# A change to a kernel

A Trainium2 kernel in Tile for eight cores. Each change is traced through the code before it is run; then its result is given, and at the end why.

## The inputs

From the reference program:

~~~python
D_MODEL = 1024
BATCH = 1
SEQ = 256
DEPTH = 1
RWKV_HEADS = 8
RWKV_HEAD_DIM = 64
RWKV_WIDTH = RWKV_HEADS * RWKV_HEAD_DIM
DECAY_LORA = 64
ICLR_LORA = 64
GATE_LORA = 128
ATTN_HEADS = 8
ATTN_HEAD_DIM = 64
ATTN_WIDTH = ATTN_HEADS * ATTN_HEAD_DIM
MOBA_BLOCK = 256
MOBA_TOP_K = 3
Q_CHUNK = 128
POOL_WINDOWS = (2, 4, 8, 16)
POOL_GROUPS = 4
POOL_GROUP_DIM = 128
POOL_WIDTH = POOL_GROUPS * POOL_GROUP_DIM
N_BRANCH = 3
D_FF = 4 * D_MODEL
RMS_EPS = 1e-6
GN_EPS = 64e-5
NEG_INF = -1e30
RWKV_IN = 3 * RWKV_WIDTH + DECAY_LORA + ICLR_LORA + GATE_LORA
ATTN_IN = 3 * ATTN_WIDTH
GATE_IN = N_BRANCH * D_MODEL
N_IN = RWKV_IN + ATTN_IN + POOL_WIDTH + GATE_IN
kernel_name = 'hybrid_rwkv7_moba_pool_gated_block'
_drawn_inputs = setup_float32
def setup_float32(seed: int = 0) -> dict:
    key = jax.random.key(0)
    ks = jax.random.split(key, 24)
    L, D, W = DEPTH, D_MODEL, RWKV_WIDTH
    nrm = lambda k, s: jax.random.normal(k, s, jnp.float32)
    return {
        'x': nrm(ks[0], (BATCH, SEQ, D)),
        'norm1_g': 1.0 + 0.05 * nrm(ks[1], (L, D)),
        'w_in': nrm(ks[2], (L, D, N_IN)) * D ** -0.5,
        'shift_mu': jax.random.uniform(ks[3], (L, RWKV_IN), jnp.float32),
        'w0': jax.random.uniform(ks[4], (L, W), jnp.float32, minval=-6.0, maxval=-1.0),
        'w_up': nrm(ks[5], (L, DECAY_LORA, W)) * 0.5 * DECAY_LORA ** -0.5,
        'a0': 0.5 * nrm(ks[6], (L, W)),
        'a_up': nrm(ks[7], (L, ICLR_LORA, W)) * 0.5 * ICLR_LORA ** -0.5,
        'g_up': nrm(ks[8], (L, GATE_LORA, W)) * GATE_LORA ** -0.5,
        'k_k': 0.85 + 0.05 * nrm(ks[9], (L, W)),
        'k_a': 1.0 + 0.05 * nrm(ks[10], (L, W)),
        'r_k': 0.1 * nrm(ks[11], (L, RWKV_HEADS, RWKV_HEAD_DIM)),
        'lnx_g': 1.0 + 0.05 * nrm(ks[12], (L, W)),
        'lnx_b': 0.01 * nrm(ks[13], (L, W)),
        'qn_g': 1.0 + 0.05 * nrm(ks[14], (L, ATTN_HEAD_DIM)),
        'kn_g': 1.0 + 0.05 * nrm(ks[15], (L, ATTN_HEAD_DIM)),
        'pool_w': nrm(ks[16], (L, POOL_GROUPS, POOL_GROUP_DIM, POOL_GROUP_DIM)) * POOL_GROUP_DIM ** -0.5,
        'pool_scale': 1.0 + 0.1 * nrm(ks[17], (L, POOL_WIDTH)),
        'w_branch': nrm(ks[18], (L, N_BRANCH, W, D)) * W ** -0.5,
        'w_out': nrm(ks[19], (L, D, D)) * D ** -0.5,
        'norm2_g': 1.0 + 0.05 * nrm(ks[20], (L, D)),
        'w_ff1': nrm(ks[21], (L, D, D_FF)) * D ** -0.5,
        'w_ff2': nrm(ks[22], (L, D_FF, D)) * D_FF ** -0.5,
    }
def setup_float32(seed=0):
    import zlib
    import numpy as np
    out = dict(_drawn_inputs(seed))
    spreads = {}
    factors = {'w_up': 8.0,
     'k_k': 17.884,
     'k_a': 3.54,
     'lnx_g': 4.091,
     'lnx_b': 30.041,
     'qn_g': 8.0,
     'kn_g': 8.0}
    for name, (base, spread) in spreads.items():
        noise = np.random.default_rng([zlib.crc32(name.encode()), seed]).standard_normal(out[name].shape)
        drawn = base * np.exp(spread * noise) if base else spread * noise
        out[name] = __import__('jax').numpy.asarray(drawn.astype(out[name].dtype))
    for name, factor in factors.items():
        out[name] = (out[name] * factor).astype(out[name].dtype)
    return out
def setup_inputs():
    return {k: jnp.asarray(v).astype(jnp.bfloat16) for k, v in setup_float32(0).items()}
~~~

## The kernel

This version passes the check below. Parts that the changes do not touch are left out, as marked.

~~~python
import math
import ml_dtypes
import numpy as np
from concourse import bass, mybir
BF = mybir.dt.bfloat16
F32 = mybir.dt.float32
ALU = mybir.AluOpType
ACT = mybir.ActivationFunctionType
AX = mybir.AxisListType
ENG = mybir.EngineType
G8 = [list(range(8))]
MESH = ("core_a", "core_b", "hbm")
T, D = 256, 1024
C_DECAY = math.exp(-0.5)
def input_shard_spec():
    return {
# ... lines 17 to 19 left out
        "w_up": (None, None, MESH), "a_up": (None, None, MESH), "g_up": (None, None, MESH),
# ... lines 21 to 27 left out
def _tables():
# ... lines 29 to 31 left out
    for c in range(8):
        slope = 2.0 ** (-8.0 * (c + 1) / 8)
        w = (2, 4, 8, 16)[c // 2]
        for b, (tb, sb) in enumerate(((0, 0), (1, 0), (1, 1))):
            t, s = tb * 128 + p, sb * 128 + f
            tab[c, :, b * 128:(b + 1) * 128] = np.where(s <= t, -slope * (t - s), -1e30)
        for b, (sb, tb) in enumerate(((0, 0), (0, 1), (1, 1))):
            s, t = sb * 128 + p, tb * 128 + f
            band = ((s <= t) & (s > t - w)) / np.minimum(t + 1, w)
            tab[c, :, 384 + b * 128:384 + (b + 1) * 128] = band - (s == t)
    return tab.astype(ml_dtypes.bfloat16)
def _masks():
    p = np.arange(128)[:, None]
    f = np.arange(128)[None, :]
    bd = (p // 32) == (f // 32)
    su, sl, iu = p < f, p > f, p <= f
    cen = np.zeros((128, 64))
# ... lines 49 to 68 stand in the diff
                assert step() is not None
            continue
        credit += gap
# ... lines 72 to 81 stand in the diff
        with tc.manual_schedule(engines={ENG.PE, ENG.Activation, ENG.DVE, ENG.SP}):
            _body(tc, nc, ins, outs, sb, pp)
def _body(tc, nc, ins, outs, sb, pp):
    out = outs[0]
    V, S, P, TE, SY = nc.vector, nc.scalar, nc.gpsimd, nc.tensor, nc.sync
    tab_d = nc.inline_tensor(_tables(), name="tab")
    msk_d = nc.inline_tensor(_masks(), name="msk")
    mm = TE.matmul
    def st(name, shape, dt=BF):
        return sb.tile(shape, dt, name=name)
# ... lines 92 to 98 stand in the diff
                                           **({"rearrange": pat} if pat.startswith("R p S") else {"repeat": pat}))
            cc.wait_inc(cc.sems[0], 16, acquire=[dst])
    prA = st("prA", [16, 128])
    prB = st("prB", [16, 128])
    prC = st("prC", [16, 128])
    warm = st("warm", [128, 1], F32)
    V.memset(warm[:], 0.0)
    V.memset(prB[:], 0.0)
    V.memset(prC[:], 0.0)
    x = ins["x"][0]
    xa = [st(f"xa{h}", [128, 1024]) for h in range(2)]
    for h in range(2):
        SY.dma_start(out=xa[h][:], in_=x[h * 128:(h + 1) * 128, :])
    msk = st("msk", [128, 832])
    ident = msk[:, 0:128]
    mu = ins["shift_mu"][0]
    S.dma_start(out=ident, in_=msk_d[:, 0:128])
    S.dma_start(out=prA[8:10, :], in_=mu[1536:1792].rearrange("(a b) -> a b", a=2))
    pid = SY.partition_id()
    win = ins["w_in"][0].rearrange("(k p) c -> p k c", p=128)
    SY.dma_start(out=prA[0:8, :], in_=ins["norm1_g"][0].rearrange("(k p) -> k p", k=8))
    w_lora = st("w_lora", [128, 8, 256])
# ... lines 121 to 144 stand in the diff
    SY.dma_start(out=w_p[:], in_=win[:, :, bass.ds((pid // 2) * 128 + 3328, 128)])
    w_g = [st(f"w_g{n}", [128, 8, 128]) for n in range(3)]
    for n in range(3):
        SY.dma_start(out=w_g[n][:], in_=win[:, :, bass.ds(pid * 128 + 3840 + n * 1024, 128)])
    wbr = ins["w_branch"][0]
    wb_ap = st("wb_ap", [128, 8, 128])
    wb_r = st("wb_r", [64, 8, 128])
    SY.dma_start(out=wb_ap[0:64], in_=wbr[1].rearrange("(r p) c -> p r c", p=64))
    SY.dma_start(out=wb_ap[64:128], in_=wbr[2].rearrange("(r p) c -> p r c", p=64))
    SY.dma_start(out=wb_r[:], in_=wbr[0].rearrange("(r p) c -> p r c", p=64))
    xs = st("xs", [128, 2, 128])
    SY.dma_start(out=xs[:], in_=x.rearrange("(h p) d -> p h d", p=128)[:, :, bass.ds(pid * 128, 128)])
    w_o = st("w_o", [128, 8, 128])
    SY.dma_start(out=w_o[:], in_=ins["w_out"][0].rearrange("(r p) c -> p r c", p=128))
    w_f1 = st("w_f1", [128, 8, 512])
    SY.dma_start(out=w_f1[:], in_=ins["w_ff1"][0].rearrange("(r p) c -> p r c", p=128))
    w_f2 = st("w_f2", [128, 4, 1024])
    SY.dma_start(out=w_f2[:], in_=ins["w_ff2"][0].rearrange("(j p) c -> p j c", p=128))
    S.activation(out=warm[:], in_=warm[:], func=ACT.Exp)
    ones = st("ones", [128, 256])
    V.memset(ones[:], 1.0)
    mhalf = st("mhalf", [128, 4], F32)
    V.memset(mhalf[:], -0.5)
    xnT = st("xnT", [128, 8, 256])
    ssq = st("ssq", [128, 4], F32)
    rstd = st("rstd", [128, 2], F32)
    junk = st("junk", [128, 512])
    junk2 = st("junk2", [128, 512])
    xn = [st(f"xn{h}", [128, 1024]) for h in range(2)]
    pfA = st("pfA", [128, 16], F32)
# ... lines 175 to 187 stand in the diff
            prow(prC, row, ins[n][0], P)
        prow(prC, 0, ins["r_k"][0, 0], P)
        prow(prC, 3, ins["pool_scale"][0], P, lo=64)
        prow(prC, 4, ins["norm2_g"][0], P, n=128)
        for i, n in enumerate(("lnx_g", "lnx_b")):
# ... lines 193 to 215 stand in the diff
            mm(t_[:], lhsT=w[:, k, lo:lo + n], rhs=xnT[:, k, :], start=(k == 0), stop=(k == 7))
            if k % step == step - 1:
                yield 107 * step
    def proj(t_, w, lo, n):
        for _ in proj_steps(t_, w, lo, n):
            pass
    def shift_mix(m, p_, n, om, muc):
        S.activation(out=m[:], in_=p_[:], func=ACT.Copy, scale=om)
        V.scalar_tensor_tensor(out=m[:, 1:256], in0=p_[:, 0:255], scalar=muc, in1=m[:, 1:256], op0=ALU.mult, op1=ALU.add)
    hB = st("hB", [64, 8], F32)
    dB = st("dB", [64, 8], F32)
    hC = st("hC", [128, 8], F32)
    rkc = st("rkc", [64, 1])
    R = {}
    yap = st("yap", [128, 256])
    yapg = st("yapg", [128, 8, 256])
    gates = [st(f"gate{n}", [128, 256]) for n in range(3)]
    m12 = st("m12", [128, 256])
    id2 = st("id2", [128, 128])
    g1l = st("g1l", [128, 2, 64])
    g2l = st("g2l", [128, 2, 64])
    r_ = st("r_", [64, 256])
    k2 = st("k2", [64, 256])
    v_ = st("v_", [64, 256])
    vc = st("vc", [128, 2, 64])
    h2 = (slice(0, 128), slice(128, 256))
    def rwkv():
        p_wa = ps("p_wa", [128, 256])
        proj(p_wa, w_lora, 0, 128)
        ppB = fs("ppB", [128, 7], BF)
        xwa = st("xwa", [128, 256])
        shift_mix(xwa, p_wa, 128, omA[:, 0:1], pfA[:, 8:9])
        p_k = ps("p_k", [64, 256])
        proj(p_k, w_k, 0, 64)
        TE.transpose(out=ppB[:], in_=prB[0:7, :], identity=ident[0:7, 0:7])
        S.activation(out=xwa[0:64, :], in_=xwa[0:64, :], func=ACT.Tanh)
        V.tensor_copy(out=hB[:, 0:7], in_=ppB[0:64, :])
        V.tensor_scalar(out=dB[:, 0:2], in0=hB[:, 0:2], scalar1=0.5, scalar2=None, op0=ALU.mult)
        V.tensor_scalar(out=dB[:, 2:5], in0=hB[:, 2:5], scalar1=-1.0, scalar2=1.0, op0=ALU.mult, op1=ALU.add)
        V.tensor_scalar(out=dB[:, 5:6], in0=hB[:, 5:6], scalar1=-1.0, scalar2=None, op0=ALU.mult)
        V.tensor_scalar(out=dB[:, 6:7], in0=hB[:, 6:7], scalar1=0.5, scalar2=None, op0=ALU.mult)
        V.tensor_scalar(out=dB[:, 7:8], in0=hB[:, 6:7], scalar1=-0.5, scalar2=1.0, op0=ALU.mult, op1=ALU.add)
        za = ps("za", [64, 256])
        mm(za[:], lhsT=w_up[64:128, :], rhs=xwa[64:128, :], start=True, stop=True)
        zw = ps("zw", [64, 256])
        mm(zw[:], lhsT=w_up[0:64, :], rhs=xwa[0:64, :], start=True, stop=True)
        k_ = st("k_", [64, 256])
        S.activation(out=k_[:], in_=p_k[:], func=ACT.Copy, scale=dB[:, 3:4])
        V.scalar_tensor_tensor(out=k_[:, 1:256], in0=p_k[:, 0:255], scalar=hB[:, 3:4], in1=k_[:, 1:256],
                               op0=ALU.mult, op1=ALU.add)
        thw = st("thw", [64, 256], F32)
        S.activation(out=thw[:], in_=zw[:], func=ACT.Tanh, scale=0.5, bias=dB[:, 0:1])
        tha = st("tha", [64, 256])
        S.activation(out=tha[:], in_=za[:], func=ACT.Tanh, scale=0.5, bias=dB[:, 1:2])
        ksq = st("ksq", [64, 256])
        S.activation(out=ksq[:], in_=k_[:], func=ACT.Square, scale=hB[:, 5:6])
        cs = st("cs", [64, 256], F32)
        V.tensor_tensor_scan(out=cs[:], data0=thw[:], data1=ones[0:64, :], initial=0.0, op0=ALU.add, op1=ALU.add)
        p_r = ps("p_r", [64, 256])
        proj(p_r, w_r, 0, 64)
        eb = st("eb", [64, 2], F32)
        V.tensor_scalar(out=eb[:, 0:1], in0=cs[:, 127:128], scalar1=0.5 * C_DECAY, scalar2=None, op0=ALU.mult)
        V.tensor_scalar(out=eb[:, 1:2], in0=cs[:, 127:128], scalar1=-0.5 * C_DECAY, scalar2=None, op0=ALU.mult)
        av = st("av", [64, 256])
        P.tensor_scalar(out=av[:], in0=tha[:], scalar1=0.5, scalar2=0.5, op0=ALU.mult, op1=ALU.add)
# ... lines 281 to 286 stand in the diff
        ep = st("ep", [64, 257])
        V.memset(ep[:, 0:1], 0.0)
        en = st("en", [64, 256])
        S.activation(out=ep[:, 1:257], in_=cs[:], func=ACT.Exp, scale=-0.5 * C_DECAY, bias=eb[:, 0:1])
        S.activation(out=en[:], in_=cs[:], func=ACT.Exp, scale=0.5 * C_DECAY, bias=eb[:, 1:2])
        kr2 = st("kr2", [128, 2], F32)
        V.tensor_scalar(out=kr2[:], in0=kn2[:], scalar1=1e-24, scalar2=None, op0=ALU.max)
        V.reciprocal(out=kr2[:], in_=kr2[:])
        kdg = st("kdg", [128, 2, 128])
        for b in range(2):
# ... lines 297 to 302 stand in the diff
        p_v = ps("p_v", [64, 256])
        proj(p_v, w_v, 0, 64)
        ar = st("ar", [64, 2, 256])
        bk = st("bk", [64, 2, 256])
        V.scalar_tensor_tensor(out=ar[:, 0, :], in0=k_[:], scalar=dB[:, 5:6], in1=ep[:, 0:256], op0=ALU.mult,
                               op1=ALU.mult)
# ... lines 309 to 315 stand in the diff
        for c in range(2):
            t_ = ps(f"pmn{c}", [128, 2, 128])
            mm(t_[:, 0, :], lhsT=b_t[:, h2[c]], rhs=a_t[:, h2[c]], start=True, stop=True)
            mm(t_[:, 1, :], lhsT=a_t[:, h2[c]], rhs=b_t[:, h2[c]], start=True, stop=True)
            pmn.append(t_)
        for c in range(2):
            MN[c] = st(f"MN0_{c}", [128, 2, 128])
            V.tensor_tensor(out=MN[c][:], in0=pmn[c][:], in1=msk[:, 128:384].rearrange("p (b f) -> p b f", b=2),
                            op=ALU.mult)
            Y[c] = st(f"Y0_{c}", [128, 128])
            V.tensor_tensor(out=Y[c][:], in0=MN[c][:, 0, :], in1=ident, op=ALU.add)
        yield 400
        def square(j, c):
            t_ = ps(f"psq{j}_{c}", [128, 2, 128])
            m, n = MN[c][:, 0, :], MN[c][:, 1, :]
            mm(t_[:, 1, :], lhsT=m, rhs=n, start=True, stop=True)
            nw = st(f"MN{j}_{c}", [128, 2, 128])
            if j < 4:
                mm(t_[:, 0, :], lhsT=n, rhs=m, start=True, stop=True)
                S.activation(out=nw[:], in_=t_[:], func=ACT.Copy)
            else:
                S.activation(out=nw[:, 1, :], in_=t_[:, 1, :], func=ACT.Copy)
            MN[c] = nw
        def grow(j, c):
            t_ = ps(f"pY{j}_{c}", [128, 128])
            mm(t_[:], lhsT=MN[c][:, 1, :], rhs=Y[c][:], start=True, stop=True)
            nw = st(f"Y{j}_{c}", [128, 128])
            V.tensor_tensor(out=nw[:], in0=t_[:], in1=Y[c][:], op=ALU.add)
            Y[c] = nw
        square(1, 0)
        square(1, 1)
        for c in range(2):
            No[c] = st(f"No{c}", [128, 128])
            V.tensor_tensor(out=No[c][:], in0=pmn[c][:, 1, :], in1=msk[:, 384:512], op=ALU.mult)
        V.scalar_tensor_tensor(out=r_[:, 1:256], in0=p_r[:, 0:255], scalar=hB[:, 2:3], in1=r_[:, 1:256], op0=ALU.mult,
# ... lines 351 to 364 stand in the diff
        for c in range(2):
            old = MN[c]
            square(3, c)
# ... lines 368 to 374 stand in the diff
        t_ = ps("pak0", [128, 2, 128])
        mm(t_[:], lhsT=k_t[:, h2[0]], rhs=ar[:, :, h2[0]], start=True, stop=True)
        V.tensor_tensor(out=akq[0][:], in0=t_[:], in1=msk[:, 512:768].rearrange("p (b f) -> p b f", b=2), op=ALU.mult)
        for c in range(2):
            old = MN[c]
            square(4, c)
# ... lines 381 to 387 stand in the diff
        S.activation(out=vc[:], in_=pvc[:], func=ACT.Copy)
        grow(4, 0)
        grow(4, 1)
        wv0 = st("wv0", [128, 64])
        pw0 = ps("pw0", [128, 64])
        mm(pw0[:], lhsT=akq[0][:, 0, :], rhs=vc[:, 0, :], start=True, stop=True)
        S.activation(out=wv0[:], in_=pw0[:], func=ACT.Copy)
# ... lines 395 to 401 stand in the diff
            mm(t_[:, 0, :], lhsT=Y[c][:], rhs=No[c][:], start=True, stop=True)
            mm(t_[:, 1, :], lhsT=No[c][:], rhs=Y[c][:], start=True, stop=True)
            g_ = st(f"GG{c}", [128, 2, 128])
            S.activation(out=g_[:], in_=t_[:], func=ACT.Copy)
            GG.append(g_)
        gmat(0)
        pt0 = ps("pt0", [128, 64])
        mm(pt0[:], lhsT=Y[0][:], rhs=wv0[:], start=True, stop=True)
        tv0 = st("tv0", [128, 64])
# ... lines 411 to 417 stand in the diff
        pt1 = ps("pt1", [128, 64])
        mm(pt1[:], lhsT=GG[0][:, 1, :], rhs=tv0[:], start=True, stop=True)
        S.activation(out=G2T[:], in_=pG2[:], func=ACT.Copy)
        tv1 = st("tv1", [128, 64])
        V.tensor_tensor(out=tv1[:], in0=pt1[:], in1=tv0[:], op=ALU.add)
        V.tensor_tensor(out=GI1[:], in0=GG[1][:, 1, :], in1=ident, op=ALU.add)
        qb = st("qb", [128, 2, 128])
        pqb = ps("pqb", [128, 2, 128])
# ... lines 426 to 432 stand in the diff
        mm(pt2[:], lhsT=G2T[:], rhs=tv1[:], start=True, stop=True)
        u0 = st("u0", [128, 64])
        V.tensor_tensor(out=u0[:], in0=pt2[:], in1=tv1[:], op=ALU.add)
        pS1 = ps("pS1", [128, 128])
        mm(pS1[:], lhsT=GG[1][:, 0, :], rhs=GG[1][:, 1, :], start=True, stop=True)
        S1 = st("S1", [128, 128])
        V.tensor_tensor(out=S1[:], in0=pS1[:], in1=GI1[:], op=ALU.add)
        off = st("off", [128, 4, 128])
        poff = ps("poff", [128, 4, 128])
        mm(poff[:, 0:2, :], lhsT=k_t[:, h2[0]], rhs=ar[:, :, h2[1]], start=True, stop=True)
        mm(poff[:, 2:4, :], lhsT=b_t[:, h2[0]], rhs=ar[:, :, h2[1]], start=True, stop=True)
        S.activation(out=off[:], in_=poff[:], func=ACT.Copy)
# ... lines 445 to 447 left out
        R["yrg"] = [st(f"yrg{h}", [64, 8, 128]) for h in range(2)]
        def norm_a(c):
            osq = st(f"osq{c}", [128, 64])
            S.activation(out=osq[:], in_=po[c][:], func=ACT.Square, scale=0.125, accum_out=ov[:, c:c + 1])
            V.tensor_scalar(out=ov[:, c:c + 1], in0=ov[:, c:c + 1], scalar1=64e-5, scalar2=None, op0=ALU.add)
            P.tensor_tensor(out=ov[:, c:c + 1], in0=ov[:, c:c + 1], in1=mhalf[:, 0:1], op=ALU.pow)
        def norm_b(c):
            y1 = st(f"y1_{c}", [128, 64])
            V.scalar_tensor_tensor(out=y1[:], in0=po[c][:], scalar=ov[:, c:c + 1], in1=g1l[:, c, :], op0=ALU.mult,
                                   op1=ALU.mult)
            pyr = ps(f"pyr{c}", [64, 128])
            mm(pyr[:], lhsT=g2l[:, c, :], rhs=ident, start=True, stop=False)
            mm(pyr[:], lhsT=y1[:], rhs=ident, start=False, stop=True)
# ... lines 461 to 467 stand in the diff
        mm(pw1[:], lhsT=akq[1][:, 0, :], rhs=vc[:, 1, :], start=True, stop=False)
        mm(pw1[:], lhsT=off[:, 0, :], rhs=vc[:, 0, :], start=False, stop=False)
        mm(pw1[:], lhsT=off[:, 2, :], rhs=u0[:], start=False, stop=True)
        Z1 = st("Z1", [128, 128])
        S.activation(out=Z1[:], in_=pZ[:], func=ACT.Copy)
        wv1 = st("wv1", [128, 64])
        V.tensor_copy(out=wv1[:], in_=pw1[:])
        po[1] = ps("po1", [128, 64])
# ... lines 476 to 482 stand in the diff
        V.tensor_copy(out=tv3[:], in_=pt3[:])
        yield "g2l"
        norm_b(0)
        pt4 = ps("pt4", [128, 64])
# ... lines 487 to 498 stand in the diff
        xg = st("xg", [128, 256])
        shift_mix(xg, p_xg, 128, omA[:, 1:2], pfA[:, 9:10])
        yield 50
        S.activation(out=xg[:], in_=xg[:], func=ACT.Tanh, scale=0.5)
        yield 50
        V.tensor_scalar(out=xg[:], in0=xg[:], scalar1=0.5, scalar2=0.5, op0=ALU.mult, op1=ALU.add)
        ppC = fs("ppC", [128, 5], BF)
        TE.transpose(out=ppC[:], in_=prC[0:5, :], identity=ident[0:5, 0:5])
        V.tensor_copy(out=hC[:, 0:5], in_=ppC[:])
        V.tensor_copy(out=rkc[:], in_=ppC[0:64, 0:1])
        V.tensor_scalar(out=hC[:, 5:6], in0=hC[:, 4:5], scalar1=0.5, scalar2=None, op0=ALU.mult)
        V.tensor_scalar(out=id2[:], in0=ident, scalar1=2.0, scalar2=None, op0=ALU.mult)
        yield 100
        pg = fs("pg", [128, 2, 64])
        for b in range(2):
            mm(pg[:, b, :], lhsT=xg[:, h2[b]], rhs=g_up[:], start=True, stop=True)
        yield 100
        gt_ = st("gt_", [128, 2, 64])
# ... lines 517 to 523 stand in the diff
        pbo = fs("pbo", [128, 2])
        pvt = fs("pvt", [128, 2, 64], BF)
        for b in range(2):
            TE.transpose(out=pvt[:, b, :], in_=v_[:, h2[b]], identity=ident[0:64, 0:64])
            mm(pbo[:, b:b + 1], lhsT=rk[:, h2[b]], rhs=rkc[:], start=True, stop=True)
        yield 150
        bo = st("bo", [128, 2], F32)
        V.tensor_copy(out=bo[:], in_=pbo[:])
        for b in range(2):
            V.scalar_tensor_tensor(out=g2l[:, b, :], in0=pvt[:, b, :], scalar=bo[:, b:b + 1], in1=lnx[:, 1, :],
                                   op0=ALU.mult, op1=ALU.add)
        V.tensor_tensor(out=g2l[:], in0=g2l[:], in1=gt_[:], op=ALU.mult)
        R["g2l"] = True
    def attention():
        ptok = fs("ptok", [128, 2, 192])
# ... lines 539 to 546 stand in the diff
        qj = st("qj", [128, 64])
        for h in range(2):
            for i in range(2):
                S.activation(out=qj[:], in_=ptok[:, h, i * 64:(i + 1) * 64], func=ACT.Square, scale=0.125,
                             accum_out=qss[:, h, i:i + 1])
            yield 50
        qsf = qss[:].rearrange("p a b -> p (a b)")
        V.tensor_scalar(out=qsf, in0=qsf, scalar1=1e-6, scalar2=None, op0=ALU.add)
        P.tensor_tensor(out=qsf, in0=qsf, in1=mhalf[:], op=ALU.pow)
        yield 300
        yield 300
        pqt = fs("pqt", [64, 2, 256], BF)
# ... lines 559 to 563 left out
        for h in range(2):
            for i in range(2):
                TE.transpose(out=pqt[:, i, h2[h]], in_=tok[:, h, i * 64:(i + 1) * 64], identity=ident)
        yield 200
        qk_n = st("qk_n", [64, 2, 256])
        for i in range(2):
            S.activation(out=qk_n[:, i, :], in_=pqt[:, i, :], func=ACT.Copy, scale=hC[0:64, 1 + i:2 + i])
# ... lines 571 to 573 left out
        pl, lg, mx, pe, sm, ptp = ({} for _ in range(6))
        for h in range(2):
            n = 128 * (h + 1)
            pl[h] = fs(f"pl{h}", [128, n])
            mm(pl[h][:], lhsT=qk_n[:, 0, h2[h]], rhs=qk_n[:, 1, 0:n], start=True, stop=True)
# ... lines 579 to 585 left out
        for h in range(2):
# ... lines 587 to 589 left out
            S.activation(out=pe[h][:], in_=lg[h][:], func=ACT.Exp, bias=mx[h][:], accum_out=sm[h][:])
# ... lines 591 to 595 left out
        for h in range(2):
            n = 128 * (h + 1)
            ptp = fs(f"ptp{h}", [128, n], BF)
            for b in range(h + 1):
                TE.transpose(out=ptp[:, b * 128:(b + 1) * 128], in_=pe[h][:, b * 128:(b + 1) * 128], identity=ident)
            yield 100
            S.activation(out=pT[:, h * 128:h * 128 + n], in_=ptp[:], func=ACT.Copy)
            yield 50
        pya = fs("pya", [64, 256])
        mm(pya[:, 0:128], lhsT=va[:, 0, :], rhs=pT[:, 0:128], start=True, stop=True)
        mm(pya[:, 128:256], lhsT=va[:, 0, :], rhs=pT[:, 128:256], start=True, stop=False)
        mm(pya[:, 128:256], lhsT=va[:, 1, :], rhs=pT[:, 256:384], start=False, stop=True)
        yield 200
        S.activation(out=yap[0:64, :], in_=pya[:], func=ACT.Copy)
        R["attn"] = True
    def pool_gates():
        pu = fs("pu", [128, 2, 128])
        for h in range(2):
            for k in range(8):
                mm(pu[:, h, :], lhsT=xnT[:, k, h2[h]], rhs=w_p[:, k, :], start=(k == 0), stop=(k == 7))
                if k % 4 == 3:
                    yield 220
        us = st("us", [128, 2, 128])
        S.activation(out=us[:], in_=pu[:], func=ACT.Copy)
        yield 100
        pd = fs("pd", [128, 256])
        mm(pd[:, 0:128], lhsT=us[:, 0, :], rhs=tab[:, 384:512], start=True, stop=True)
        mm(pd[:, 128:256], lhsT=us[:, 0, :], rhs=tab[:, 512:640], start=True, stop=False)
        mm(pd[:, 128:256], lhsT=us[:, 1, :], rhs=tab[:, 640:768], start=False, stop=True)
        yield 160
        dT = st("dT", [128, 256])
        V.tensor_copy(out=dT[:], in_=pd[:])
        yield 100
        pyp = fs("pyp", [128, 256])
        mm(pyp[64:128, :], lhsT=pool_w[:], rhs=dT[:], start=True, stop=True)
        yield 100
        V.tensor_scalar(out=yap[64:128, :], in0=pyp[64:128, :], scalar1=hC[64:128, 3:4], scalar2=None, op0=ALU.mult)
        for n in (1, 2, 0):
            pgt = fs(f"pgt{n}", [128, 256])
# ... lines 635 to 646 stand in the diff
        for i, lo in ((0, 0), (1, 64)):
            pb_ = fs(f"pb{i}", [128, 256])
            for r in range(8):
                mm(pb_[:], lhsT=wb_ap[lo:lo + 64, r, :], rhs=yapg[lo:lo + 64, r, :], start=(r == 0), stop=(r == 7))
                if r % 2:
                    yield 214
            m_ = st(f"mb{i}", [128, 256])
# ... lines 654 to 660 stand in the diff
        for r in range(8):
            mm(pbr[:], lhsT=wb_r[:, r, :], rhs=R["yrg"][h][:, r, :], start=(r == 0), stop=(r == 7))
        m0 = st(f"m0_{h}", [128, 128])
        V.scalar_tensor_tensor(out=m0[:], in0=gates[0][:, h2[h]], scalar=1.0, in1=pbr[:], op0=ALU.add, op1=ALU.mult)
        mg = st(f"mg{h}", [128, 128])
        V.tensor_tensor(out=mg[:], in0=m0[:], in1=m12[:, h2[h]], op=ALU.add)
        mgg[h] = st(f"mgg{h}", [128, 8, 128])
        bcast("mg", mgg[h][:], mg[:], 8, f"e2{h}")
        px[h] = ps(f"px{h}", [128, 128])
        mm(px[h][:], lhsT=xs[:, h, :], rhs=id2[:], start=True, stop=False)
    def wout(h):
# ... lines 672 to 674 left out
        V.tensor_scalar(out=x1g[:], in0=px[h][:], scalar1=hC[:, 5:6], scalar2=None, op0=ALU.mult)
        x1gg[h] = st(f"x1gg{h}", [128, 8, 128])
        bcast("x1", x1gg[h][:], x1g[:], 8, f"e3{h}")
    def x1tok(h):
        px2 = fs(f"px2_{h}", [128, 128])
# ... lines 680 to 682 left out
        V.scalar_tensor_tensor(out=x1t[h][:], in0=px2[:], scalar=0.5, in1=xs[:, h, :], op0=ALU.mult, op1=ALU.add)
        jk = st(f"jk{h}", [128, 128])
        sq2[h] = st(f"sq2{h}", [128, 1], F32)
        S.activation(out=jk[:], in_=x1t[h][:], func=ACT.Square, scale=1.0 / 32, accum_out=sq2[h][:])
# ... lines 687 to 690 left out
        V.tensor_reduce(out=s2[h][:], in_=sq2g[:].rearrange("p r o -> p o r"), axis=AX.X, op=ALU.add)
        V.tensor_scalar(out=s2[h][:], in0=s2[h][:], scalar1=1e-6, scalar2=None, op0=ALU.add)
        V.reciprocal(out=s2[h][:], in_=s2[h][:])
    def ffn(h):
        act = []
        pf2 = [ps(f"pf2_{h}_{q}", [128, 4, 128]) for q in range(2)]
# ... lines 697 to 699 left out
        for j in range(4):
            pz = fs(f"pz{h}_{j}", [128, 128])
            for r in range(8):
                mm(pz[:], lhsT=w_f1[:, r, j * 128:(j + 1) * 128], rhs=x1gg[h][:, r, :], start=(r == 0), stop=(r == 7))
            rl = st(f"rl{h}_{j}", [128, 128])
            S.activation(out=rl[:], in_=pz[:], func=ACT.Relu)
            aj = st(f"aj{h}_{j}", [128, 128])
# ... lines 707 to 713 left out
        V.tensor_copy(out=fp[:, 4:8, :], in_=pf2[1][:])
        S.activation(out=fp[:, 0:4, :], in_=pf2[0][:], func=ACT.Copy)
        fg[h] = st(f"fg{h}", [128, 8, 128])
        bcast("ff", fg[h][:], fp[:], 8, f"e5{h}", "R p S f -> S p R f")
    def final(h):
        pfin = ps(f"pfin{h}", [128, 128])
        for r in range(8):
            mm(pfin[:], lhsT=ident, rhs=fg[h][:, r, :], start=(r == 0), stop=(r == 7))
        of = st(f"of{h}", [128, 128])
        V.scalar_tensor_tensor(out=of[:], in0=pfin[:], scalar=s2[h][:], in1=x1t[h][:], op0=ALU.mult, op1=ALU.add)
        ofg = st(f"ofg{h}", [128, 8, 128])
# ... lines 725 to 738 stand in the diff
~~~

## The check

Each version is built for the chip and then run in the instruction-level simulator with its race detector on. The run must end, and the outputs must be finite and agree with the reference within bounds. A version can fail by a data race, a semaphore race, a deadlock, NaN or inf, wrong values, a read of memory that it has not written, or a refusal by the build. The simulator fills memory that was never written with NaN and refuses most reads of bytes that still belong to an earlier tile. Tile gives a tile its slot at its first write; tiles of one tag take their slots in the order in which the code first writes them, while other ready work may be reordered; a deadlock over slots is found when the kernel is built.

## Change 1, to the kernel above

~~~diff
--- before.py
+++ after.py
@@ -49,20 +49,26 @@
     cen[:64] = np.eye(64) - 1.0 / 64
     parts = [np.eye(128), 1.0 * (su & bd), 1.0 * (sl & bd), 1.0 * (sl & ~bd), 1.0 * su, 1.0 * iu, cen]
     return np.concatenate(parts, axis=1).astype(ml_dtypes.bfloat16)
-def _interleave(main, fillers, done):
+def _interleave(main, fillers, done, idle):
     fillers = list(fillers)
-    credit, turn = 0, 0
+    turn = 0
     def step():
         nonlocal turn
-        while fillers:
+        tried = 0
+        while fillers and tried < len(fillers):
             turn %= len(fillers)
             try:
                 cost = next(fillers[turn])
-                turn += 1
-                return cost
             except StopIteration:
                 fillers.pop(turn)
+                tried = 0
+                continue
+            turn += 1
+            if cost is not None:
+                return cost
+            tried += 1
         return None
+    credit = 0
     for gap in main:
         if isinstance(gap, str):
             while gap not in done:
@@ -72,10 +78,13 @@
         while credit > 0:
             cost = step()
             if cost is None:
+                idle(credit)
+                credit = 0
                 break
             credit -= cost
     while step() is not None:
         pass
+    assert not fillers
 def kernel(tc, ins, outs):
     nc = tc.nc
     with tc.sbuf_pool(name="sb", bufs=1) as sb, tc.psum_pool(name="ps", bufs=8) as pp:
@@ -92,7 +101,16 @@
     def ps(name, shape, dt=F32):
         return pp.tile(shape, dt, name=name, tag="m", bufs=5)
     def fs(name, shape, dt=F32):
-        return pp.tile(shape, dt, name=name, tag="f", bufs=3)
+        return pp.tile(shape, dt, name=name, tag="f", bufs=2)
+    zz = st("zz", [128, 256])
+    V.memset(zz[:], 0.0)
+    wps = pp.tile([128, 256], F32, name="wps", tag="w", bufs=1)
+    def idle(ns):
+        n = int(ns * 2.4) // 128
+        while n > 0:
+            w = 256 if n > 1 else 128
+            mm(wps[:, 0:w], lhsT=zz[:, 0:128], rhs=zz[:, 0:w], start=True, stop=True)
+            n -= w // 128
     def bcast(name, dst, src, n, stream, pat="R p f -> S p R f"):
         with tc.collective(replica_groups=G8, shared_outs=[dst], sems=1, stream=stream) as cc:
             cc.remote_dma_broadcast_einops(dst, src, remote_sem=cc.sems[0],
@@ -121,24 +139,24 @@
     SY.dma_start(out=w_lora[:], in_=win[:, :, 1536:1792])
     def prow(t_, row, ap, eng=SY, lo=0, n=64):
         eng.dma_start(out=t_[row:row + 1, lo:lo + n], in_=ap.unsqueeze(0))
+    w_r, w_k, w_v = (st(f"w_{n}", [128, 8, 64]) for n in "rkv")
+    SY.dma_start(out=w_k[:], in_=win[:, :, bass.ds(pid * 64 + 512, 64)])
     prow(prB, 0, ins["w0"][0])
     prow(prB, 1, ins["a0"][0])
     w_up = st("w_up", [128, 64])
     SY.dma_start(out=w_up[0:64, :], in_=ins["w_up"][0])
     SY.dma_start(out=w_up[64:128, :], in_=ins["a_up"][0])
     SY.dma_start(out=prB[2:5, 0:64], in_=mu[0:1536].rearrange("(i c) -> i c", i=3)[:, bass.ds(pid * 64, 64)])
-    w_r, w_k, w_v = (st(f"w_{n}", [128, 8, 64]) for n in "rkv")
-    SY.dma_start(out=w_k[:], in_=win[:, :, bass.ds(pid * 64 + 512, 64)])
     prow(prB, 5, ins["k_k"][0])
     prow(prB, 6, ins["k_a"][0])
     SY.dma_start(out=w_r[:], in_=win[:, :, bass.ds(pid * 64, 64)])
     SY.dma_start(out=w_v[:], in_=win[:, :, bass.ds(pid * 64 + 1024, 64)])
+    w_at = st("w_at", [128, 8, 192])
+    for i, o in enumerate((1792, 2304, 2816)):
+        SY.dma_start(out=w_at[:, :, i * 64:(i + 1) * 64], in_=win[:, :, bass.ds(pid * 64 + o, 64)])
     SY.dma_start(out=msk[:, 128:832], in_=msk_d[:, 128:832])
     g_up = st("g_up", [128, 64])
     SY.dma_start(out=g_up[:], in_=ins["g_up"][0])
-    w_at = st("w_at", [128, 8, 192])
-    for i, o in enumerate((1792, 2304, 2816)):
-        SY.dma_start(out=w_at[:, :, i * 64:(i + 1) * 64], in_=win[:, :, bass.ds(pid * 64 + o, 64)])
     tab = st("tab", [128, 768])
     SY.dma_start(out=tab[:], in_=tab_d[bass.ds(pid, 1)].rearrange("o p f -> (o p) f"))
     w_p = st("w_p", [128, 8, 128])
@@ -175,13 +193,38 @@
     omA = st("omA", [128, 2], F32)
     g1b = st("g1b", [128, 8])
     pows = []
-    for h in range(2):
+    idle(20 * 107)
+    def sumsq(h):
         S.activation(out=junk[:], in_=xa[h][:, 0:512], func=ACT.Square, scale=1.0 / 32, accum_out=ssq[:, 2 * h:2 * h + 1])
         V.scalar_tensor_tensor(out=junk2[:], in0=xa[h][:, 512:1024], scalar=1.0 / D, in1=xa[h][:, 512:1024],
                                op0=ALU.mult, op1=ALU.mult, accum_out=ssq[:, 2 * h + 1:2 * h + 2])
+    def rs(h):
         V.scalar_tensor_tensor(out=rstd[:, h:h + 1], in0=ssq[:, 2 * h:2 * h + 1], scalar=1e-6,
                                in1=ssq[:, 2 * h + 1:2 * h + 2], op0=ALU.add, op1=ALU.add)
         pows.append(P.tensor_tensor(out=rstd[:, h:h + 1], in0=rstd[:, h:h + 1], in1=mhalf[:, 0:1], op=ALU.pow))
+    def scale_x(h):
+        for q in range(2):
+            V.tensor_scalar(out=xn[h][:, q * 512:(q + 1) * 512], in0=xa[h][:, q * 512:(q + 1) * 512],
+                            scalar1=rstd[:, h:h + 1], scalar2=None, op0=ALU.mult)
+    def flip_x(h):
+        hs = slice(h * 128, (h + 1) * 128)
+        tp = [ps(f"tp{h}_{q}", [128, 4, 128], BF) for q in range(2)]
+        for k in range(8):
+            TE.transpose(out=tp[k // 4][:, k % 4, :], in_=xn[h][:, k * 128:(k + 1) * 128], identity=ident)
+        for k in (5, 6, 7):
+            S.activation(out=xnT[:, k, hs], in_=tp[1][:, k - 4, :], func=ACT.Copy, scale=pfA[:, k:k + 1])
+        V.tensor_tensor(out=xnT[:, 0:4, hs], in0=tp[0][:], in1=g1b[:, 0:4].unsqueeze(2).to_broadcast([128, 4, 128]),
+                        op=ALU.mult)
+        V.tensor_scalar(out=xnT[:, 4, hs], in0=tp[1][:, 0, :], scalar1=pfA[:, 4:5], scalar2=None, op0=ALU.mult)
+    sumsq(0)
+    rs(0)
+    sumsq(1)
+    ppA = ps("ppA", [128, 10], BF)
+    TE.transpose(out=ppA[:], in_=prA[0:10, :], identity=ident[0:10, 0:10])
+    S.activation(out=pfA[:, 0:10], in_=ppA[:], func=ACT.Copy)
+    V.tensor_copy(out=g1b[:], in_=ppA[:, 0:8])
+    scale_x(0)
+    rs(1)
     with tc.issue_after(pows[1].ins):
         lnx = st("lnx", [128, 2, 64])
         for row, n in ((1, "qn_g"), (2, "kn_g")):
@@ -193,23 +236,9 @@
             P.dma_start(out=lnx[:, i, :], in_=ins[n][:, :].to_broadcast([128, 64]))
         pool_w = st("pool_w", [128, 64])
         P.dma_start(out=pool_w[:], in_=ins["pool_w"][0, 0])
-    ppA = ps("ppA", [128, 10], BF)
-    TE.transpose(out=ppA[:], in_=prA[0:10, :], identity=ident[0:10, 0:10])
-    S.activation(out=pfA[:, 0:10], in_=ppA[:], func=ACT.Copy)
-    V.tensor_copy(out=g1b[:], in_=ppA[:, 0:8])
-    for h in range(2):
-        tp = ps(f"tp{h}", [128, 8, 128], BF)
-        for q in range(2):
-            V.tensor_scalar(out=xn[h][:, q * 512:(q + 1) * 512], in0=xa[h][:, q * 512:(q + 1) * 512],
-                            scalar1=rstd[:, h:h + 1], scalar2=None, op0=ALU.mult)
-            for k in range(4 * q, 4 * q + 4):
-                TE.transpose(out=tp[:, k, :], in_=xn[h][:, k * 128:(k + 1) * 128], identity=ident)
-        hs = slice(h * 128, (h + 1) * 128)
-        V.tensor_tensor(out=xnT[:, 0:4, hs], in0=tp[:, 0:4, :], in1=g1b[:, 0:4].unsqueeze(2).to_broadcast([128, 4, 128]),
-                        op=ALU.mult)
-        for k in (4, 5, 6):
-            S.activation(out=xnT[:, k, hs], in_=tp[:, k, :], func=ACT.Copy, scale=pfA[:, k:k + 1])
-        V.tensor_scalar(out=xnT[:, 7, hs], in0=tp[:, 7, :], scalar1=pfA[:, 7:8], scalar2=None, op0=ALU.mult)
+    flip_x(0)
+    scale_x(1)
+    flip_x(1)
     V.tensor_scalar(out=omA[:], in0=pfA[:, 8:10], scalar1=-1.0, scalar2=1.0, op0=ALU.mult, op1=ALU.add)
     def proj_steps(t_, w, lo, n, step=8):
         for k in range(8):
@@ -281,6 +310,7 @@
         kf = st("kf", [64, 256])
         P.tensor_scalar(out=kf[:], in0=tha[:], scalar1=dB[:, 6:7], scalar2=dB[:, 7:8], op0=ALU.mult, op1=ALU.add)
         P.tensor_tensor(out=k2[:], in0=k_[:], in1=kf[:], op=ALU.mult)
+        yield 300
         kn2 = ps("kn2", [128, 2])
         for b in range(2):
             mm(kn2[:, b:b + 1], lhsT=ksq[:, h2[b]], rhs=ones[0:64, 0:1], start=True, stop=True)
@@ -297,6 +327,7 @@
             V.tensor_scalar(out=kdg[:, b, :], in0=ident, scalar1=kr2[:, b:b + 1], scalar2=None, op0=ALU.mult)
         ka = st("ka", [64, 256])
         V.scalar_tensor_tensor(out=ka[:], in0=k_[:], scalar=hB[:, 5:6], in1=av[:], op0=ALU.mult, op1=ALU.mult)
+        yield 400
         pkr = ps("pkr", [64, 256])
         for b in range(2):
             mm(pkr[:, h2[b]], lhsT=ones[:, 0:64], rhs=kdg[:, b, :], start=True, stop=True)
@@ -309,7 +340,7 @@
         V.tensor_tensor(out=ka[:], in0=pkr[:], in1=ka[:], op=ALU.mult)
         V.tensor_tensor(out=bk[:, 0, :], in0=ka[:], in1=en[:], op=ALU.mult)
         S.activation(out=r_[:], in_=p_r[:], func=ACT.Copy, scale=dB[:, 2:3])
-        yield 400
+        yield 900
         a_t, r_t, b_t, k_t = ar[:, 0, :], ar[:, 1, :], bk[:, 0, :], bk[:, 1, :]
         MN, No, Y = [None, None], [None, None], [None, None]
         pmn = []
@@ -351,14 +382,14 @@
                                op1=ALU.add)
         V.tensor_tensor(out=k_t, in0=k2[:], in1=en[:], op=ALU.mult)
         V.tensor_tensor(out=r_t, in0=r_[:], in1=ep[:, 1:257], op=ALU.mult)
-        yield 300
+        yield 400
         for c in range(2):
             grow_old = MN[c]
             square(2, c)
             new, MN[c] = MN[c], grow_old
             grow(1, c)
             MN[c] = new
-            yield 200
+            yield 400
         S.activation(out=v_[:], in_=p_v[:], func=ACT.Copy, scale=dB[:, 4:5])
         V.scalar_tensor_tensor(out=v_[:, 1:256], in0=p_v[:, 0:255], scalar=hB[:, 4:5], in1=v_[:, 1:256], op0=ALU.mult,
                                op1=ALU.add)
@@ -368,7 +399,7 @@
             new, MN[c] = MN[c], old
             grow(2, c)
             MN[c] = new
-            yield 200
+            yield 400
         R["kr"] = True
         akq = [st(f"akq{c}", [128, 2, 128]) for c in range(2)]
         pak = []
@@ -381,7 +412,7 @@
             new, MN[c] = MN[c], old
             grow(3, c)
             MN[c] = new
-            yield 150
+            yield 400
         pvc = ps("pvc", [128, 2, 64])
         for b in range(2):
             mm(pvc[:, b, :], lhsT=v_[:, h2[b]], rhs=msk[0:64, 768:832], start=True, stop=True)
@@ -395,7 +426,7 @@
         t_ = ps("pak1", [128, 2, 128])
         mm(t_[:], lhsT=k_t[:, h2[1]], rhs=ar[:, :, h2[1]], start=True, stop=True)
         V.tensor_tensor(out=akq[1][:], in0=t_[:], in1=msk[:, 512:768].rearrange("p (b f) -> p b f", b=2), op=ALU.mult)
-        yield 200
+        yield 400
         GG = []
         def gmat(c):
             t_ = ps(f"pG{c}", [128, 2, 128])
@@ -411,7 +442,7 @@
         V.tensor_copy(out=tv0[:], in_=pt0[:])
         gmat(1)
         GI1 = st("GI1", [128, 128])
-        yield 250
+        yield 400
         pG2 = ps("pG2_0", [128, 128])
         mm(pG2[:], lhsT=GG[0][:, 0, :], rhs=GG[0][:, 1, :], start=True, stop=True)
         G2T = st("G2T", [128, 128])
@@ -426,7 +457,7 @@
         for c in range(2):
             mm(pqb[:, c, :], lhsT=b_t[:, h2[c]], rhs=r_t[:, h2[c]], start=True, stop=True)
         V.tensor_tensor(out=qb[:], in0=pqb[:], in1=msk[:, 640:768].unsqueeze(1).to_broadcast([128, 2, 128]), op=ALU.mult)
-        yield 100
+        yield 400
         po = [ps("po0", [128, 64]), None]
         mm(po[0][:], lhsT=akq[0][:, 1, :], rhs=vc[:, 0, :], start=True, stop=False)
         pt2 = ps("pt2", [128, 64])
@@ -461,7 +492,7 @@
             V.tensor_copy(out=yr[c][:], in_=pyr[:])
             bcast("yr", R["yrg"][c][:], yr[c][:], 8, f"e1{c}")
         norm_a(0)
-        yield 100
+        yield 400
         pZ = ps("pZ", [128, 128])
         mm(pZ[:], lhsT=GG[1][:, 0, :], rhs=S1[:], start=True, stop=True)
         pw1 = ps("pw1", [128, 64])
@@ -476,7 +507,7 @@
         mm(po[1][:], lhsT=off[:, 1, :], rhs=vc[:, 0, :], start=True, stop=False)
         mm(po[1][:], lhsT=akq[1][:, 1, :], rhs=vc[:, 1, :], start=False, stop=False)
         mm(po[1][:], lhsT=off[:, 3, :], rhs=u0[:], start=False, stop=False)
-        yield 100
+        yield 400
         pt3 = ps("pt3", [128, 64])
         mm(pt3[:], lhsT=Y[1][:], rhs=wv1[:], start=True, stop=True)
         tv3 = st("tv3", [128, 64])
@@ -487,12 +518,12 @@
         mm(pt4[:], lhsT=Z1[:], rhs=tv3[:], start=True, stop=True)
         u1 = st("u1", [128, 64])
         V.tensor_tensor(out=u1[:], in0=pt4[:], in1=tv3[:], op=ALU.add)
-        yield 200
+        yield 400
         mm(po[1][:], lhsT=qb[:, 1, :], rhs=u1[:], start=False, stop=True)
         norm_a(1)
         yield 600
         norm_b(1)
-        yield 300
+        yield 400
     def gate_bonus():
         p_xg = fs("p_xg", [128, 256])
         yield from proj_steps(p_xg, w_lora, 128, 128, 2)
@@ -517,7 +548,7 @@
         S.activation(out=gt_[:], in_=pg[:], func=ACT.Copy)
         P.tensor_tensor(out=g1l[:], in0=gt_[:], in1=lnx[:, 0, :].unsqueeze(1).to_broadcast([128, 2, 64]), op=ALU.mult)
         while "kr" not in R:
-            yield 100
+            yield None
         rk = st("rk", [64, 256])
         P.tensor_tensor(out=rk[:], in0=r_[:], in1=k2[:], op=ALU.mult)
         yield 100
@@ -539,8 +570,8 @@
         for h in range(2):
             for k in range(8):
                 mm(ptok[:, h, :], lhsT=xnT[:, k, h2[h]], rhs=w_at[:, k, :], start=(k == 0), stop=(k == 7))
-                if k % 2:
-                    yield 170
+                if k % 4 == 3:
+                    yield 340
         tok = st("tok", [128, 2, 192])
         V.tensor_copy(out=tok[:], in_=ptok[:])
         qss = st("qss", [128, 2, 2], F32)
@@ -635,12 +666,12 @@
             yield from proj_steps(pgt, w_g[n], 0, 128, 2)
             S.activation(out=gates[n][:], in_=pgt[:], func=ACT.Tanh, scale=0.5)
         while "attn" not in R:
-            yield 100
+            yield None
         bcast("yap", yapg[:], yap[:], 8, "e0")
         R["e0"] = True
     def branches():
         while "e0" not in R:
-            yield 100
+            yield None
         for _ in range(8):
             yield 200
         ms = []
@@ -654,7 +685,7 @@
             V.scalar_tensor_tensor(out=m_[:], in0=gates[1 + i][:], scalar=1.0, in1=pb_[:], op0=ALU.add, op1=ALU.mult)
             ms.append(m_)
         V.tensor_tensor(out=m12[:], in0=ms[0][:], in1=ms[1][:], op=ALU.add)
-    _interleave(rwkv(), [gate_bonus(), attention(), pool_gates(), branches()], R)
+    _interleave(rwkv(), [gate_bonus(), attention(), pool_gates(), branches()], R, idle)
     px, mgg, x1gg, x1t, s2, fg, sq2 = {}, {}, {}, {}, {}, {}, {}
     def branch(h):
         pbr = ps(f"pbr{h}", [128, 128])
@@ -725,14 +756,18 @@
         bcast("of", ofg[:], of[:], 8, f"e6{h}")
         SY.dma_start(out=out[0, h * 128:(h + 1) * 128, :], in_=ofg[:].rearrange("p r d -> p (r d)"))
     branch(0)
+    idle(800)
     branch(1)
+    idle(800)
     wout(0)
     x1tok(0)
     wout(1)
     x1tok(1)
     norm2(0)
+    idle(500)
     ffn(0)
     norm2(1)
     ffn(1)
+    idle(300)
     final(0)
     final(1)
~~~

### Trace

1. The hunks in order.
 - `_interleave` takes `idle`. `step` skips fillers that yield None, leftover credit goes to `idle`, and `assert not fillers` is added at the end.
 - Tag "f" goes from `bufs=3` to `bufs=2`. New are SBUF `zz`, PSUM tile `wps` (tag "w", bufs=1) and `idle`, which writes `wps`.
 - Loads move: `w_k` goes ahead of `prB`, and `w_at` ahead of the second `msk` load.
 - The prologue is split into `sumsq`, `rs`, `scale_x` and `flip_x`. `tp` becomes two half-size tiles per h under tag "m".
 - The `ppA` block moves ahead of the `issue_after` block.
 - rwkv gets new yields (300, 400) and larger ones.
 - The fillers' waits yield None, and attention's projection yields every four k.
 - `idle` calls are added in the prologue and the tail.

2. `_interleave`: can `step` return None wrongly or loop for ever? Each pass either pops a filler and sets `tried = 0`, returns a cost, or raises `tried` up to `len(fillers)`. It ends. At `yield "g2l"` the printed `assert step() is not None` needs some filler to yield a number. `R["kr"] = True` has run well before, so gate_bonus is not on its None wait. Control over the order is sound: `turn` still advances one filler per yield, in the list order gate_bonus, attention, pool_gates, branches.

3. PSUM total. The tags are m 5 + f 2 + w 1 = 8 banks, against 5 + 3 = 8 before. The largest printed tiles are `poff` [128,4,128] F32 = 2048 B per partition, `ptok` 2*192*4 = 1536 B, and `wps` 1024 B, each at most one bank. The Trainium skill's PSUM page gives 8 banks of 2 KiB, so space closes exactly.

4. `idle` operands. `zz` is [128,256] BF, cleared by `V.memset(zz[:], 0.0)` before any `idle`. `lhsT=zz[:, 0:128]`, `rhs=zz[:, 0:w]` with w of 256 or 128 gives an output of [128,w] F32 in one bank. For `idle(20 * 107)`, n = int(5136)//128 = 40, so there are 20 matmuls, and n falls by 2 to 0. For an odd n the last trip has w = 128 and n falls by 1. Nothing else reads or writes `wps`, and the Trainium skill's TensorE page says matmuls complete in program order. This closes.

5. Prologue data. `sumsq(h)` fills ssq columns 2h and 2h+1 and `rs(h)` reads those. `rs(0)` precedes `scale_x(0)`, and `rs(1)` precedes `scale_x(1)`. `pows[1]` exists once `rs(1)` has run, ahead of `issue_after`. `flip_x` writes xnT k = 0..3 (V), 4 (V) and 5, 6, 7 (S, from `tp[1]` indices 1..3): all eight, for both column halves. `pfA` and `g1b` are written by the copies from `ppA` before `flip_x(0)`. The m tiles are ppA, tp0_0, tp0_1, tp1_0, tp1_1: five for five slots, and p_wa follows after ppA's readers. Closed.

6. Moved loads. `w_k` still lands in its own tile under the same name before `proj(p_k, w_k, 0, 64)`, and `w_at` before `ptok`. `pid` is defined earlier. Closed.

7. Does a filler read hC too early with the new costs? The write `V.tensor_copy(out=hC[:, 0:5], in_=ppC[:])` falls in gate_bonus's seventh step (four projection yields, two of 50, then ppC). pool_gates reads `hC[64:128, 3:4]` in its ninth step (four pu, us, pd, dT, pyp, then this). attention reads hC only after its two yields of 300. Turns are even, so the write comes first. Closed.

8. Now tag "f" at two slots: how many f tiles are open at once? First openings:
 - gate_bonus: `p_xg = fs("p_xg", [128, 256])`, matmuls k = 0..7 with a yield of 214 after each two.
 - attention: `ptok = fs("ptok", [128, 2, 192])`, 16 matmuls with a yield of 340 after each four.
 - pool_gates: `pu = fs("pu", [128, 2, 128])`, with no gate before its first matmul.

 First main yield is 300, so credit = 300. gate_bonus issues p_xg k = 0, 1; credit 86. attention issues ptok h = 0, k = 0..3; credit -254. The second main yield is 400, so credit = 146. The turn is 2: pool_gates issues `mm(pu[:, h, :], ...)` for k = 0..3 and credit is -74.

9. Can pu have a slot there? p_xg holds one f slot: its matmuls k = 2..7 and its reader `shift_mix(xg, p_xg, ...)` come in later turns. ptok holds the other: 12 more matmuls and `V.tensor_copy(out=tok[:], in_=ptok[:])` are still to come. No earlier f tile exists, so both slots are live. The first write of pu needs p_xg or ptok released. The release of p_xg needs its k = 7 matmul, which follows pu's matmul in the PE stream, and ptok is the same.

10. Could the builder move the p_xg matmuls ahead of pu? The body runs under `tc.manual_schedule(engines={ENG.PE, ENG.Activation, ENG.DVE, ENG.SP})`, which names PE, so PE is kept in the written order. The old version's figures agree with that: with three slots, p_xg, ptok and pu fit exactly. Later, `pvt` and `pbo` with one pool_gates `pgt1` also make three, since ptok has by then been read into `tok`. The three-slot size fits the round-robin order. So the suspicion follows through to a cycle: the pu matmul waits for a slot, the slot waits for p_xg, and p_xg waits behind the pu matmul on PE.

11. Other places at two slots: gate_bonus holds `pbo` and `pvt` over `yield 150`, and both beside any attention or pool_gates tile exceed two as well. attention's `pl` is opened twice; lines between its writes and reads are left out, so nothing is claimed there. The tail has single `fs` tiles (`px2_`, `pz`) with no printed overlap across fillers.

12. Weighing. The prologue, the dummy matmuls and the scheduler rewrite hold up. The slot cut for "f" does not: three fillers open one f tile each before any finishes, and this follows from fixed costs at build time, not from timing. A cycle over slots is found when the kernel is built, so the forecast is a deadlock, met at `pu`. The remaining doubt is whether the builder may reorder PE work enough to finish p_xg first.

Verdict before the run: it deadlocks (chance of passing: 6 in 100).

### Result

The version deadlocked.

~~~text
concourse.bass_interp.DeadlockException: Deadlock detected!
Tile pu_363 (needed by I-364, InstMatmult from kernel.py::646) is waiting for a slot of tag 'f' of pool 'ps' (bufs=2); all of that tag's slots are held by p_xg_339, ptok_342.
If the tiles on a line above must be live at the same time, raise bufs= for their tag or give some of them another tag.
Core 0, ins I-365, InstMatmult from kernel.py::646 deadlocked waiting for instruction I-364, InstMatmult from kernel.py::646 to start in instruction I-365
Core 0, ins I-366, InstMatmult from kernel.py::646 deadlocked waiting for instruction I-365, InstMatmult from kernel.py::646 to start in instruction I-366
Core 0, ins I-369, InstMatmult from kernel.py::333 deadlocked waiting for instruction I-367, InstMatmult from kernel.py::646 to start in instruction I-369
Core 0, ins I-370, InstMatmult from kernel.py::333 deadlocked waiting for instruction I-369, InstMatmult from kernel.py::333 to start in instruction I-370
Core 0, ins I-372, InstMatmult from kernel.py::245 deadlocked waiting for instruction I-370, InstMatmult from kernel.py::333 to start in instruction I-372
Core 0, ins I-372, InstMatmult from kernel.py::245 deadlocked waiting for instruction I-369, InstMatmult from kernel.py::333 to start in instruction I-372
Core 0, ins I-373, InstMatmult from kernel.py::245 deadlocked waiting for instruction I-372, InstMatmult from kernel.py::245 to start in instruction I-373
Core 0, ins I-374, InstMatmult from kernel.py::245 deadlocked waiting for instruction I-369, InstMatmult from kernels/tile_own_0
~~~

## Trying a fix

Steps 8 to 10 found it: `pu_363` (I-364) needs one of two "f" slots, held by `p_xg_339` and `ptok_342`. With the three fillers taking turns in this order, three slots are required; `idle` can borrow one, since no filler then holds any. Step 11's `pbo`/`pvt` beside `pqt` and `pgt1` would need four, so their uses are made successive.

~~~diff
--- before.py
+++ after.py
@@ -102,10 +102,10 @@
         return pp.tile(shape, dt, name=name, tag="m", bufs=5)
     def fs(name, shape, dt=F32):
-        return pp.tile(shape, dt, name=name, tag="f", bufs=2)
+        return pp.tile(shape, dt, name=name, tag="f", bufs=3)
     zz = st("zz", [128, 256])
     V.memset(zz[:], 0.0)
-    wps = pp.tile([128, 256], F32, name="wps", tag="w", bufs=1)
     def idle(ns):
         n = int(ns * 2.4) // 128
+        wps = fs("wps", [128, 256]) if n > 0 else None
         while n > 0:
             w = 256 if n > 1 else 128
@@ -554,15 +554,16 @@
         yield 100
         pbo = fs("pbo", [128, 2])
+        for b in range(2):
+            mm(pbo[:, b:b + 1], lhsT=rk[:, h2[b]], rhs=rkc[:], start=True, stop=True)
+        bo = st("bo", [128, 2], F32)
+        V.tensor_copy(out=bo[:], in_=pbo[:])
         pvt = fs("pvt", [128, 2, 64], BF)
         for b in range(2):
             TE.transpose(out=pvt[:, b, :], in_=v_[:, h2[b]], identity=ident[0:64, 0:64])
-            mm(pbo[:, b:b + 1], lhsT=rk[:, h2[b]], rhs=rkc[:], start=True, stop=True)
-        yield 150
-        bo = st("bo", [128, 2], F32)
-        V.tensor_copy(out=bo[:], in_=pbo[:])
         for b in range(2):
             V.scalar_tensor_tensor(out=g2l[:, b, :], in0=pvt[:, b, :], scalar=bo[:, b:b + 1], in1=lnx[:, 1, :],
                                    op0=ALU.mult, op1=ALU.add)
         V.tensor_tensor(out=g2l[:], in0=g2l[:], in1=gt_[:], op=ALU.mult)
+        yield 150
         R["g2l"] = True
     def attention():
~~~

Three slots cover `p_xg`, `ptok` and `pu`, and PSUM closes at 5 + 3 = 8 banks. `idle` inside `_interleave` runs only when every filler waits or has ended, with its "f" tiles read. `pvt` now needs only the slot that `pbo` gives back, in one step. The risks are left-out lines around the two `pl` tiles, and a `wps` tile that is never read. Both look small, so a pass is likely. Chance of passing: 84 in 100.

The patched version passed the check.

The run confirms that the patched version has no slot cycle; it was not run on a chip. The patch cures the fault for the check. It gives up the separate bank of `wps` and the overlap of `pbo` with `pvt`. No run tested that second hunk alone. Its count with `pqt` passes over left-out lines 559 to 563, and the forecast's doubt about `pl` rests on left-out lines too.

## Why change 1 failed

The rule is that each live tile needs its own slot and that PE, named in `tc.manual_schedule`, issues in written order, so a holder's remaining matmuls cannot overtake a blocked one. It comes from the code and is borne out by the message. Before the change, the third slot protected these lines: it took in the third filler's first tile.

On a chip. The build stops while the instructions are being ordered, so no program exists and nothing reaches a chip.

The trace in hindsight. The trace reached the real cause, and steps 8 and 10 decided it. Step 9 is false in "No earlier f tile exists": `ppB = fs("ppB", [128, 7], BF)` is written before rwkv's first yield, but its read by `V.tensor_copy` lets it go, and the message lists only the two other holders. The last doubt, PE reordering, is settled: the message has I-369, a `pkr` matmul of rwkv, waiting for I-367, a `pu` matmul, to start. Step 3's list of the largest tiles leaves out `pf2`, also 2048 B per partition; it fits one bank as well. Step 10's later count for the old version is short by one: `ptok` is also read by the `qj` Squares, and those for h = 1 are written after `pbo` and `pvt` are opened. Those reads are on the Scalar engine and need no further `ptok` matmul. Step 11's first suspicion, `pbo` and `pvt` open together, was not reached; the patched version copies `pbo` before it writes `pvt`, so the pair is gone. Its remark on `pl` rests on left-out lines and was left open.

To carry over. When a change cuts the slots of a PSUM tag that interleaved generators share, write out the first round of turns and count the tiles that are open and not yet read. With PE in written order, one more open tile than slots makes a cycle when every tile that holds a slot still needs a matmul written after the blocked one, or a read that stands behind such a matmul.
